# A change to a kernel

A Trainium2 kernel in raw Bass. Each change is traced through the code before it is run; then its result is given, and at the end why.

## The inputs

From the reference program:

~~~python
D_MODEL = 2048
BATCH = 1
SEQ = 512
DEPTH = 1
CHUNK = 64
N_MIXERS = 2
EPS = 1e-6
SSM_EXPAND = 2
D_INNER = SSM_EXPAND * D_MODEL
SSM_HEADDIM = 64
SSM_HEADS = D_INNER // SSM_HEADDIM
SSM_GROUPS = 8
SSM_HEADS_PER_GROUP = SSM_HEADS // SSM_GROUPS
SSM_STATE = 128
SSM_CONV = 4
SSD_CHUNK = CHUNK
CONV_DIM = D_INNER + 2 * SSM_GROUPS * SSM_STATE
SSM_IN = D_INNER + CONV_DIM + SSM_HEADS
DT_MIN = 1e-3
DT_MAX = 1e-1
POOL_EXPAND = 2
D_POOL = POOL_EXPAND * D_MODEL
POOL_WINDOWS = (2, 4, 8, 16)
POOL_GROUPS = len(POOL_WINDOWS)
POOL_GROUP_DIM = D_POOL // POOL_GROUPS
D_MIX = D_MODEL
D_RNN = D_MIX // 2
RNN_BLOCKS = 16
RNN_BLOCK = D_RNN // RNN_BLOCKS
CONV_WIDTH = 4
LRU_C = 8.0
MLA_HEADS = 8
QK_NOPE = 128
QK_ROPE = 64
V_HEAD = 128
D_ATT = MLA_HEADS * V_HEAD
Q_LORA = 512
KV_LORA = 512
ROPE_THETA = 10000.0
Q_BLOCK = 128
IN_SPLITS = (D_RNN, D_RNN, Q_LORA, KV_LORA, QK_ROPE, D_ATT)
D_IN = D_RNN + D_RNN + Q_LORA + KV_LORA + QK_ROPE + D_ATT
ADA_SCALE = 0.5
def setup_inputs(seed=0):
    out = dict(first_inputs(seed))
    for name, value in second_inputs(seed + 1).items():
        if name != "x":
            out[name + "_2"] = value
    return out
def setup_inputs(seed=0):
    import zlib
    import numpy as np
    out = dict(_drawn_inputs(seed))
    spreads = {}
    factors = {'ssm_conv_b': 5.634,
     'b_ada_2': 5.668,
     'conv_b_2': 8.0,
     'b_rg_a_2': 200.0,
     'b_rg_x_2': 64.0,
     'q_a_norm_2': 8.0,
     'w_uq_2': 3.723,
     'kv_a_norm_2': 8.0,
     'q_norm_nope_2': 8.0,
     'q_norm_rope_2': 8.0,
     'k_norm_nope_2': 8.0,
     'k_norm_rope_2': 8.0,
     'w_rg_a_2': 2.772}
    for name, (base, spread) in spreads.items():
        noise = np.random.default_rng([zlib.crc32(name.encode()), seed]).standard_normal(out[name].shape)
        drawn = base * np.exp(spread * noise) if base else spread * noise
        out[name] = __import__('jax').numpy.asarray(drawn.astype(out[name].dtype))
    for name, factor in factors.items():
        out[name] = (out[name] * factor).astype(out[name].dtype)
    return out
~~~

## The kernel

This version passes the check below. Parts that the changes do not touch are left out, as marked.

~~~python
from contextlib import ExitStack
import numpy as np
import concourse.bass as bass
from concourse import mybir
F32 = mybir.dt.float32
F32R = mybir.dt.float32r
I32 = mybir.dt.int32
ALU = mybir.AluOpType
ACT = mybir.ActivationFunctionType
AX_X = mybir.AxisListType.X
P = 128
SEQ = 512
NT = SEQ // P
D = 2048
KB = D // P
EPS = 1e-6
D_INNER = 4096
GROUPS = 8
HPG = 8
HD = 64
HEADS = GROUPS * HPG
STATE = 128
TAPS = 4
CONV_DIM = D_INNER + 2 * GROUPS * STATE
CONV_BLOCKS = CONV_DIM // P
GB = D_INNER // GROUPS // P
Q = P
NQ = SEQ // Q
RING = 4
UKT = 4
UCOL = 256
UNIT = UKT * UCOL
# ... lines 33 to 35 left out
DT_UNITS = KB // UKT
ADA = 3 * D
ADA_COLS = ADA // GROUPS
ROW_CONV_W = (0, 48, 128, 176)
ROW_LN, ROW_QA, ROW_KVA = 96, 112, 116
ROW_NORM = 224
# ... lines 42 to 47 left out
NOPE, ROPE, VH = 128, 64, 128
QH = NOPE + ROPE
PAIRS = ATT_HEADS // 2
LORA_KB = 4
COL_QKV, COL_KR, COL_GA = 2048, 3072, 3136
LRU_C = 8.0
SM_SCALE = float(QH) ** -0.5
SERIES_TO = 0.25
# ... lines 56 to 61 stand in the diff
L_OUT1 = 1 + GROUPS * (GU // RING + 2)
U_RNN = U_OUT1 + OUT_PANELS * OUT1_UPP
RNN_PANELS, QKV_PANELS, GA_PANELS = 8, 4, 4
U_QKV = U_RNN + RNN_PANELS * UPP
U_GA = U_QKV + QKV_PANELS * UPP
U_KR = U_GA + GA_PANELS * UPP
U_PAIR = U_KR + DT_UNITS
U_OUT2 = U_PAIR + PAIRS * 4
U_END = U_OUT2 + OUT_PANELS * OUT2_UPP
def landed_before(unit):
    return L_OUT1 + (unit - U_OUT1) // RING
LRU_STEPS = 18
PAIR_STEPS = 21
# ... lines 75 to 80 stand in the diff
    def done(self, instruction):
        instruction.then_inc(self.sem, 1)
        self.n += 1
    def wait(self, behind=0):
# ... lines 85 to 92 left out
def columns(ap, start, size):
    return ap[:, bass.ds(start, size)]
def build_program(nc, x, ln_g, final_g, ssm_w_in, ssm_conv_w, ssm_conv_b, ssm_dt_bias, ssm_a_log, ssm_d,
# ... lines 96 to 99 left out
    with ctx:
# ... lines 101 to 105 left out
        def sb(name, shape, dt=F32, scope=ctx):
            return scope.enter_context(nc.sbuf_tensor(name, shape, dt))
        cs_rows = nc.dram_tensor("cs_rows", (HEADS, SEQ), F32).ap()
        y_rows = nc.dram_tensor("y_rows", (D_INNER, SEQ), F32).ap()
        x1_rows = nc.dram_tensor("x1_rows", (SEQ, D), F32).ap()
        x1n_rows = nc.dram_tensor("x1n_rows", (SEQ, D), F32).ap()
        ada_part = nc.dram_tensor("ada_part", (P, ADA), F32).ap()
        ps = ctx.enter_context(nc.psum_tensor("ps", [P, 8, 512], F32))
        w_raw = sb("w_raw", [P, RING, UNIT])
# ... lines 115 to 118 left out
        cols = sb("cols", [P, 4 * P])
        ysq = sb("ysq", [P, SEQ])
        small = sb("small", [P, 64])
        yrs, x1ss, x1rs = small[:, 0:4], small[:, 4:8], small[:, 8:12]
# ... lines 123 to 130 stand in the diff
        dcol = sb("dcol", [P, HEADS // 2], F32, scope1)
        convc = sb("convc", [P, TAPS + 1, CONV_BLOCKS], F32, scope1)
        prep = sb("prep", [P, 3 * NT, HEADS], F32, scope1)
        silu_c = sb("silu_c", [P, KB], F32, scope1)
        th_c = sb("th_c", [P, KB], F32, scope1)
# ... lines 136 to 142 left out
        alog_b = sb("alog_b", [P, HEADS], F32, scope_x)
        dtv = [sb(f"dtv{i}", [P, NT, HEADS], F32, scope_x) for i in range(6)]
# ... lines 145 to 153 stand in the diff
        th = sb("th", [P, 2, 2, SEQ], F32, scope_g)
        csb = sb("csb", [P, 2, HPG, Q], F32, scope_g)
        seg = sb("seg", [P, HPG, Q], F32, scope_g)
        xdt = sb("xdt", [P, HPG, HD], F32, scope_g)
        xw = sb("xw", [P, HPG, HD], F32, scope_g)
        ytok = sb("ytok", [P, GB, P], F32, scope_g)
        state = sb("state", [P, HPG, HD], F32, scope_g)
        btok = sb("btok", [P, P], F32, scope_g)
        cbm = sb("cbm", [P, P], F32, scope_g)
        yt = sb("yt", [P, GB, SEQ], F32, scope_g)
        ytmp = sb("ytmp", [P, SEQ], F32, scope_g)
        gprep = sb("gprep", [P, 3 * NT, HPG], F32, scope_g)
        gconv = sb("gconv", [P, TAPS + 1, 6], F32, scope_g)
        gd = sb("gd", [P, GB], F32, scope_g)
        wa = sb("wa", [P, 2 * HPG], F32, scope_g)
        we = sb("we", [P, 2 * HPG], F32, scope_g)
        scope_g.close()
        scope1.close()
        gateb = sb("gateb", [P, D])
# ... lines 173 to 183 stand in the diff
        qkvc = sb("qkvc", [P, 2 * LORA_KB, SEQ], F32, scope2)
        scope_f = ExitStack()
# ... lines 186 to 193 left out
        c_hi = sb("c_hi", [P, 2 * LORA_KB, SEQ], F32R, scope_a)
        c_lo = sb("c_lo", [P, 2 * LORA_KB, SEQ], F32R, scope_a)
        q_tok = sb("q_tok", [P, NT, 2, QH], F32, scope_a)
        kv_tok = sb("kv_tok", [P, NT, 2, NOPE + VH], F32, scope_a)
        sqt = sb("sqt", [P, NT, 2, QH], F32, scope_a)
# ... lines 199 to 216 left out
        y2_hi = sb("y2_hi", [P, KB, SEQ], F32R, scope_z)
        y2_lo = sb("y2_lo", [P, KB, SEQ], F32R, scope_z)
        xo = sb("xo", [P, NT, TCOL], F32, scope_z)
        oo = sb("oo", [P, NT, TCOL], F32, scope_z)
# ... lines 221 to 252 left out
        unit_used = sem("unit_used")
# ... lines 254 to 267 left out
        z_acc_freed = sem("z_acc_freed")
        z_tanh_ready = sem("z_tanh_ready")
        conv_summed = sem("conv_summed")
# ... lines 271 to 284 left out
        yt_free = sem("yt_free")
# ... lines 286 to 289 left out
        ada_stored = sem("ada_stored")
# ... lines 291 to 294 left out
        y_in_landed = [sem(f"y_in_landed{i}") for i in range(2)]
        y_hi_ready = sem("y_hi_ready")
        y_lo_ready = sem("y_lo_ready")
        x_in_landed = sem("x_in_landed")
        d_bank_done = sem("d_bank_done")
        d_bank_freed = sem("d_bank_freed")
        x1_free = sem("x1_free")
# ... lines 302 to 377 left out
        x_tok = x[0].rearrange("(t p) n -> p t n", p=P)
        x1_tok = x1_rows.rearrange("(t p) n -> p t n", p=P)
# ... lines 380 to 387 left out
        def walk(eng, body, steps=None, per=0):
            body(0, False, True)
            with eng.Fori(1, GROUPS) as g:
                if steps:
                    steps.enter(g, per)
                body(g, True, True)
            if steps:
                steps.leave(GROUPS - 1, per)
            body(GROUPS, True, False)
        @block.sync
        def _(sp):
# ... lines 399 to 423 left out
            for u in range(DT_UNITS):
                sp.dma_start(unit_ap(w_raw, u, HEADS), w_in_rows[:, u * UKT:(u + 1) * UKT,
                             D_INNER + CONV_DIM:]).then_inc(raw_landed[u], 16)
            sp.wait_ge(unit_used, DT_UNITS)
            sp.wait_ge(cs_stored, 16)
            def body(g, prev, cur):
                if not cur:
                    return
                for u in range(GU):
# ... lines 433 to 435 left out
                    dst = unit_ap(w_raw, s)
                    src = w_in_rows[:, kq * UKT:(kq + 1) * UKT, :]
                    if p == 0:
                        loads = [(dst[:, :, h * P:(h + 1) * P], src,
                                  g * P + 2 * D_INNER + h * GROUPS * P, P) for h in range(2)]
                    elif p == 3:
                        loads = [(dst[:, k:k + 2, :], src[:, k:k + 2, :], g * GB * P, UCOL) for k in (2, 0)]
                    else:
                        at = (D_INNER if p < 3 else 0) + (p - 1) % 2 * UCOL
                        loads = [(dst, src, g * GB * P + at, UCOL)]
                    wait = sp.snap(g * GU + u + DT_UNITS - RING + 1) if prev else u + DT_UNITS - RING + 1
                    loads = [(to, rows_, sp.snap(at) if prev else at, n) for to, rows_, at, n in loads]
                    sp.wait_ge(lo_ready, wait)
                    for to, rows_, at, n in loads:
                        sp.dma_start(to, rows_[:, :, bass.ds(at, n)]).then_inc(raw_landed[s], 16)
                    if u < KB:
                        ada_at = sp.snap(g * ADA_COLS) if prev else 0
                        used = sp.snap(g * KB + u - 1) if prev else u - 1
                        if u >= 2 or prev:
                            sp.wait_ge(ada_used, used)
                        sp.dma_start(ada_raw[:, u % 2, :],
                                     w_ada_rows[:, u, bass.ds(ada_at, ADA_COLS)]
                                     ).then_inc(ada_landed[u % 2], 16)
            walk(sp, body)
            def load(unit, slot, view, src):
                sp.wait_ge(lo_ready, unit)
                sp.dma_start(view, src).then_inc(raw_landed[slot], 16)
# ... lines 463 to 480 stand in the diff
                for u in range(UPP):
                    n = unit + u - RING + 1
                    load(n if isinstance(n, int) else sp.snap(n), u % RING, unit_ap(w_raw, u % RING),
                         w2_rows[:, u * UKT:(u + 1) * UKT, bass.ds(at, UCOL)])
            load_panel(0, U_RNN, 0)
# ... lines 486 to 491 stand in the diff
            sp.dma_start(fgb[:], final_g.partition_broadcast(P)).then_inc(fgb_landed, 16)
            sp.dma_start(rt_i[:], positions_2[0].rearrange("(t p) -> p t", p=P),
# ... lines 494 to 501 left out
            with sp.Fori(1, RNN_PANELS) as i:
                load_panel(i, i * UPP + U_RNN, i * UCOL)
            with sp.Fori(0, QKV_PANELS) as i:
                load_panel(i, i * UPP + U_QKV, i * UCOL + COL_QKV)
            with sp.Fori(0, GA_PANELS) as i:
                load_panel(i, i * UPP + U_GA, i * UCOL + COL_GA)
            for u in range(DT_UNITS):
                load(U_KR + u - RING + 1, u, unit_ap(w_raw, u, ROPE),
# ... lines 510 to 512 left out
            with sp.Fori(0, PAIRS) as i:
                for u in range(4):
                    cols_, rows_ = (2 * QH, uq_rows) if u < 2 else (TCOL, ukv_rows)
                    n = sp.snap(i * 4 + (U_PAIR + u - RING + 1))
                    at = sp.snap(i * cols_)
                    load(n, u, tok_view(w_raw, u, cols_),
                         rows_[:, u % 2 * TKT:(u % 2 + 1) * TKT, bass.ds(at, cols_)])
            w_rows = w_out_2[0].rearrange("(k p) n -> p k n", p=P)
            def out2_units(i, us):
                fixed = isinstance(i, int)
                at = i * TCOL if fixed else sp.snap(i * TCOL)
                for u in us:
                    n = i * OUT2_UPP + (U_OUT2 + u - RING + 1)
                    load(n if fixed else sp.snap(n), u % RING, tok_view(w_raw, u % RING),
                         w_rows[:, u * TKT:(u + 1) * TKT, bass.ds(at, TCOL)])
            def out2_rest(i):
                fixed = isinstance(i, int)
                at = i * TCOL if fixed else sp.snap(i * TCOL)
                n = i + 1 if fixed else sp.snap(i + 1)
                sp.wait_ge(xo_free, n)
                sp.dma_start(xo[:], x1n_tok[:, :, bass.ds(at, TCOL)]).then_inc(xo_landed, 16)
                out2_units(i, range(RING, OUT2_UPP))
            out2_units(0, range(RING))
            sp.wait_ge(unit_used, U_OUT2)
            sp.wait_ge(head_read, ATT_HEADS)
            sp.sem_inc(xo_free, 1)
# ... lines 539 to 543 left out
        def _(pool):
# ... lines 545 to 561 left out
            pool.sem_inc(consts_made, 1)
# ... lines 563 to 565 left out
            nc.gpsimd.memset(xraw[:], 0.0).then_inc(pads_zeroed, 1)
            def load_cs(g, c):
                src = cs_rows[bass.ds(g * HPG, HPG), c * Q:(c + 1) * Q]
# ... lines 569 to 571 left out
            pool.sem_inc(yt_free, 1)
            def body(g, prev, cur):
                gp = g - 1
                if prev:
# ... lines 576 to 578 left out
                    if cur:
# ... lines 580 to 582 left out
                if cur:
                    pool.wait_ge(ada_used, g * KB + KB)
                    pool.dma_start(columns(ada_part, g * ADA_COLS, ADA_COLS), ada_acc[:]).then_inc(ada_stored, 16)
                if prev:
                    pool.wait_ge(yt_ready, gp * NQ + NQ)
                    pool.wait_ge(z_acc_freed, 2 * g)
                    nc.gpsimd.tensor_tensor(yt[:], yt[:], gz[:], ALU.mult).then_inc(gated, 1)
                    pool.wait_ge(gated, g)
                    pool.dma_start(y_rows[bass.ds(gp * GB * P, GB * P), :].rearrange("(b p) n -> p b n", p=P),
# ... lines 592 to 594 left out
                        st.wait()
                        st.done(nc.gpsimd.tensor_tensor(ysq[:], ysq[:], ytmp[:], ALU.add))
                        st.wait()
# ... lines 598 to 610 stand in the diff
            pool.sem_inc(gates_free, 1)
            with pool.Fori(0, RNN_BLOCKS) as j:
                pool.wait_ge(gates_free, j + 1)
                for kind, w in enumerate((w_rg_a_2, w_rg_x_2)):
                    for h in range(2):
                        pool.dma_start(wblk[h * 64:(h + 1) * 64, kind, h * 64:(h + 1) * 64],
                                       w[0, bass.ds(j * 2 + h, 1), :, :].rearrange("o i j -> (o i) j")
                                       ).then_inc(wblk_landed, 16)
            pool.wait_ge(unit_used, U_PAIR)
# ... lines 620 to 631 left out
            with pool.Fori(0, PAIRS) as g:
# ... lines 633 to 649 left out
                nc.gpsimd.tensor_tensor(qpe[:, :, :, 0:ROPE // 2], rt[0][:], rt[1][:], ALU.subtract)
# ... lines 651 to 654 left out
        def _(act):
# ... lines 656 to 667 left out
            def hi(g, u):
# ... lines 669 to 673 left out
                else:
                    act.wait_ge(raw_landed[s], (g * 7 + 1 + 2 + u // RING + u // (3 * UPP)) * 16)
                    act.wait_ge(unit_used, before - RING + 1)
                    n = UNIT
                nc.scalar.activation(w_hi[:, s, 0:n], w_raw[:, s, 0:n], ACT.Copy).then_inc(hi_ready, 1)
            for u in range(DT_UNITS):
                hi(None, u)
            for kb in range(KB):
                act.wait_ge(x_turned, kb + 1)
                nc.scalar.activation(hn_hi[:, kb, :], ps[:, kb % 8, :], ACT.Copy,
                                     scale=cols[:, ROW_LN + kb:ROW_LN + kb + 1]).then_inc(hn_hi_ready, 1)
            act.wait_ge(dt_abs_ready, 1)
            nc.scalar.activation(dtv[1][:], dtv[1][:], ACT.Exp, scale=-1.0)
# ... lines 687 to 691 left out
            def take_raw(g, j):
                act.wait_ge(unit_used, g * GU + (j + 1) * UPP + DT_UNITS)
                if not isinstance(g, int) or g:
                    act.wait_ge(conv_summed, g * 3)
                b = 2 * (j % 2)
                nc.scalar.activation(xraw[:, 2 * j:2 * j + 2, 3:], ps[:, b:b + 2, :], ACT.Copy
                                     ).then_inc(x_acc_freed, 1)
            def conv_tanh(g, j):
                act.wait_ge(conv_summed, g * 3 + j + 1)
                if j == 0 and (not isinstance(g, int) or g):
                    act.wait_ge(z_acc_freed, g * 2)
# ... lines 703 to 706 left out
            def z_tanh(g, j):
                act.wait_ge(unit_used, g * GU + (4 + j) * UPP + DT_UNITS)
                act.wait_ge(conv_done, g * 3 + 2 + j)
                b = 2 * (1 - j)
                nc.scalar.activation(th[:, 1 - j, :, :], ps[:, b:b + 2, :], ACT.Tanh, scale=0.5
# ... lines 712 to 717 left out
            def body(g, prev, cur):
                gp = g - 1
                for u in range(GU):
                    if cur:
                        hi(g, u)
                    if prev and u == 2:
# ... lines 724 to 756 stand in the diff
                act.wait_ge(x1t_landed[t], 16)
                nc.scalar.activation(xh[:, t, :], x1t[:, t, :], ACT.Square, accum_out=x1ss[:, t:t + 1]
# ... lines 759 to 769 left out
            for kb in range(KB):
                act.wait_ge(h_mod_ready, kb + 1)
                nc.scalar.activation(h_hi[:, kb, :], adab[:, kb % 4 * SEQ:(kb % 4 + 1) * SEQ], ACT.Copy
                                     ).then_inc(h_hi_ready, 1)
            act.wait_ge(lru_abs_ready, 1)
            nc.scalar.activation(le[1][:], le[1][:], ACT.Exp, scale=-1.0).then_inc(lru_exp_ready, 1)
# ... lines 776 to 780 left out
            def panels(part, unit, count, dst, lru=None):
                fb = part * 8
                with act.Fori(0, count) as i:
                    for u in range(UPP):
                        if u == UPP - 1:
                            act.wait_ge(f_bank_done, i + (part * 4 + 1))
                            nc.scalar.activation(dst[:, bass.ds(i * 2, 1), :], ps[:, 0:1, :], ACT.Copy
                                                 ).then_inc(f_bank_freed, 1)
                            act.wait_ge(unit_used, i * UPP + (unit + UPP))
                            nc.scalar.activation(dst[:, bass.ds(i * 2 + 1, 1), :], ps[:, 1:2, :], ACT.Copy
                                                 ).then_inc(f_bank_freed, 1)
                        split_hi(i * UPP + (unit + RING + u), u, i + (landed_before(unit) + 2))
# ... lines 793 to 795 left out
                        if u == 1:
                            act.wait_ge(gates_summed, i + (lru + 1))
                            nc.scalar.activation(lt[1][:], ps[:, 4, :], ACT.Tanh, bias=lc[:, 5:6], scale=0.5)
                            nc.scalar.activation(lt[2][:], ps[:, 5, :], ACT.Tanh, bias=lc[:, 6:7], scale=0.5
                                                 ).then_inc(gates_free, 1)
                            nc.scalar.activation(lt[3][:], gr[:, bass.ds(j, 1), :].rearrange("p o n -> p (o n)"),
                                                 ACT.Tanh, scale=0.5).then_inc(gates_ready, 1)
# ... lines 803 to 815 left out
            act.wait_ge(unit_used, U_PAIR)
# ... lines 817 to 830 left out
            def pair(g, prev, cur):
                gp = g - 1
                for k in range(8):
                    if cur and k in (2, 4):
                        to, n, r = (q_tok, 2 * QH, rsq) if k == 2 else (kv_tok, TCOL, rskv)
                        act.wait_ge(unit_used, g * 4 + (U_PAIR + k))
# ... lines 837 to 865 left out
                if cur:
# ... lines 867 to 870 left out
                    nc.scalar.activation(qpt[:], ps[:, 4, :], ACT.Copy).then_inc(qk_ready, 1)
# ... lines 872 to 876 left out
            act.wait_ge(unit_used, U_OUT2)
            for b in range(KB):
                src = xr[:, b, :] if b < 8 else ga[:, b - 8, :]
                nc.scalar.activation(y2_hi[:, b, :], src, ACT.Copy).then_inc(y2_hi_ready, 1)
            def out2_panel(i, last):
# ... lines 882 to 886 left out
                act.dma_start(out_tok[:, :, bass.ds(i * TCOL, TCOL)], oo[:]).then_inc(out_stored, 16)
# ... lines 888 to 890 left out
            act.wait_ge(out_stored, 16 * (OUT_PANELS + 1))
        @block.vector
        def _(dve):
# ... lines 894 to 903 left out
            nc.vector.tensor_copy(cols[:], ps[:, 7, :]).then_inc(cols_ready, 1)
# ... lines 905 to 921 left out
            def lo(g, u):
# ... lines 923 to 925 left out
                nc.vector.tensor_tensor(w_lo[:, s, 0:n], w_raw[:, s, 0:n], w_hi[:, s, 0:n].bitcast(F32),
                                        ALU.subtract).then_inc(lo_ready, 1)
# ... lines 928 to 930 left out
            dve.wait_ge(unit_used, DT_UNITS)
# ... lines 932 to 973 left out
            def ada_rows(g, k):
                dve.wait_ge(ada_landed[k % 2], (g * (KB // 2) + k // 2 + 1) * 16)
                if k == 0:
                    if not isinstance(g, int) or g:
                        dve.wait_ge(ada_stored, g * 16)
# ... lines 979 to 985 left out
            def conv(g, j):
# ... lines 987 to 992 left out
                for k in (2, 1, 0):
                    for b in range(2):
# ... lines 995 to 998 left out
                        if (k, b) == (0, 1):
                            tap.then_inc(conv_summed, 1)
# ... lines 1001 to 1007 left out
            def z_silu(g, j):
# ... lines 1009 to 1012 left out
                nc.vector.scalar_tensor_tensor(gz[:, 2 * j:2 * j + 2, :], th[:, 1 - j, :, :], 1.0,
                                               ps[:, b:b + 2, :], ALU.add, ALU.mult).then_inc(z_acc_freed, 1)
# ... lines 1015 to 1058 left out
            def chunk_skip(gp, c):
                dve.wait_ge(ytok_turned, gp * NQ + c + 1)
                if c == 0:
                    dve.wait_ge(yt_free, gp + 1)
# ... lines 1063 to 1067 left out
            def body(g, prev, cur):
# ... lines 1069 to 1071 left out
                    st.wait()
                for u in range(GU):
                    if cur:
# ... lines 1075 to 1080 stand in the diff
                        chunk_skip(gp, u // 3 - 2)
                    if prev and u in (3, 6, 9, 12):
# ... lines 1083 to 1088 stand in the diff
                        conv(g, 0)
                    if cur and u == 16:
                        conv(g, 1)
                    if cur and u == 17:
                        conv_silu(g, 0)
                        conv(g, 2)
                    if cur and u == 18:
                        conv_silu(g, 1)
# ... lines 1097 to 1135 stand in the diff
                dve.wait_ge(x1_std_ready, n)
                st.done(nc.vector.reciprocal(x1rs, x1rs))
# ... lines 1138 to 1144 left out
            st.done(nc.vector.tensor_tensor(shc, ps[:, 4, 0:KB], cols[:, ROW_SHIFT_B:ROW_SHIFT_B + KB], ALU.add))
            st.done(nc.vector.scalar_tensor_tensor(scc, ps[:, 5, 0:KB], 1.0, cols[:, ROW_SCALE_B:ROW_SCALE_B + KB],
# ... lines 1147 to 1157 left out
            for kb in range(KB + 1):
# ... lines 1159 to 1163 left out
                if kb:
                    dve.wait_ge(h_hi_ready, kb)
                    at = slice((kb - 1) % 4 * SEQ, ((kb - 1) % 4 + 1) * SEQ)
                    nc.vector.tensor_tensor(h_lo[:, kb - 1, :], adab[:, at], h_hi[:, kb - 1, :].bitcast(F32),
                                            ALU.subtract).then_inc(h_lo_ready, 1)
            dve.sem_inc(f_bank_freed, 2)
            for k in range(TAPS):
                st.done(nc.vector.tensor_copy(lconst[:, k, :], cols[:, ROW_CONV2_W + 8 * k:ROW_CONV2_W + 8 * k + 8]))
            st.done(nc.vector.tensor_copy(lconst[:, 4, :], cols[:, ROW_CONV2_B:ROW_CONV2_B + 8]))
            for k, at in ((5, ROW_RG_A), (6, ROW_RG_X)):
                st.done(nc.vector.tensor_scalar(lconst[:, k, :], cols[:, at:at + 8], 0.5, None, ALU.mult))
            lam = cols[:, ROW_LRU:ROW_LRU + 8]
# ... lines 1176 to 1251 left out
            def lru_logs(gb, n):
# ... lines 1253 to 1271 left out
                nc.vector.tensor_tensor(lt[4][:], lt[4][:], lt[5][:], ALU.subtract).then_inc(var_ready, 1)
# ... lines 1273 to 1291 left out
            dve.wait_ge(unit_used, U_PAIR)
# ... lines 1293 to 1300 left out
            dve.sem_inc(latent_var_ready, 1)
# ... lines 1302 to 1410 left out
            dve.sem_inc(z_bank_freed, NT)
            dve.wait_ge(y2_lo_ready, KB)
            dve.sem_inc(out_stored, 16)
            def out2_panel(i, last):
                for u in range(OUT2_UPP):
                    if u == OUT2_UPP - 1:
                        dve.wait_ge(xo_landed, i * 16 + 16)
                        dve.wait_ge(out_stored, i * 16 + 16)
                        for t in range(NT):
                            if t < NT - 1:
                                dve.wait_ge(z_bank_done, i * (NT - 1) + t + 1)
                            else:
                                dve.wait_ge(unit_used, i * OUT2_UPP + (U_OUT2 + OUT2_UPP))
# ... lines 1424 to 1428 left out
                        dve.sem_inc(xo_free, 1)
# ... lines 1430 to 1435 left out
        def _(pe):
# ... lines 1437 to 1454 left out
            def three(out_, a_hi, a_lo, b_hi, b_lo, start, stop):
                nc.tensor.matmul(out_, a_hi, b_hi, start=start, stop=False)
                nc.tensor.matmul(out_, a_hi, b_lo, start=False, stop=False)
                return nc.tensor.matmul(out_, a_lo, b_hi, start=False, stop=stop)
            for u in range(DT_UNITS):
# ... lines 1460 to 1468 left out
                mm.then_inc(unit_used, 1)
# ... lines 1470 to 1478 left out
            def project(g, u):
                p, kq = divmod(u, UPP)
                s = u % RING
                if kq == 0:
                    if p == 0:
                        if not isinstance(g, int) or g:
                            pe.wait_ge(z_acc_freed, g * 2)
# ... lines 1486 to 1488 left out
                for k in range(UKT):
                    kb = kq * UKT + k
                    for n in range(2):
                        w = [unit_ap(r, s)[:, k, n * P:(n + 1) * P] for r in (w_hi, w_lo)]
                        mm = three(ps[:, 2 * (p % 2) + n, :], *w, hn_hi[:, kb, :], hn_lo[:, kb, :],
                                   kb == 0, kb == KB - 1)
                mm.then_inc(unit_used, 1)
# ... lines 1496 to 1525 left out
            def body(g, prev, cur):
                gp = g - 1
                for u in range(GU):
                    if cur:
                        project(g, u)
                    if prev and u in (1, 4, 7, 10):
                        chunk_turn(gp, u // 3)
                    if prev and u in (3, 6, 9, 12):
# ... lines 1534 to 1542 stand in the diff
                        freed(t)
# ... lines 1544 to 1565 stand in the diff
                    for b in range(KB):
                        mm = nc.tensor.matmul(ps[:, 4 + k, b:b + 1], adab[:, b * P:(b + 1) * P], ones[:, 0:1],
                                              start=True, stop=True)
                else:
                    pe.wait_ge(d_bank_freed, NT * (OUT_PANELS + 1))
# ... lines 1571 to 1584 left out
            def panels(part, unit, count, lru=None):
                with pe.Fori(0, count) as i:
                    for u in range(UPP):
                        pe.wait_ge(lo_ready, i * UPP + (unit + u + 1))
                        for n in range(2):
                            if u == 0:
                                pe.wait_ge(f_bank_freed, i * 2 + (part * 8 + n + 1))
                            for k in range(UKT):
                                kb = u * UKT + k
                                w = [unit_ap(r, u)[:, k, n * P:(n + 1) * P] for r in (w_hi, w_lo)]
                                mm = three(ps[:, n, :], *w, h_hi[:, kb, :], h_lo[:, kb, :],
# ... lines 1596 to 1598 left out
                        mm.then_inc(unit_used, 1)
# ... lines 1600 to 1612 left out
            for u in range(DT_UNITS):
# ... lines 1614 to 1620 left out
                mm.then_inc(unit_used, 1)
# ... lines 1622 to 1633 left out
            pe.sem_inc(pe_turned, 1)
            pe.wait_ge(kpt_ready, 1)
            pe.wait_ge(c_lo_ready, 2 * LORA_KB)
# ... lines 1637 to 1666 left out
            def pair(g, prev, cur):
# ... lines 1668 to 1671 left out
                for k in range(10):
                    if cur and k < 4:
                        half = k % 2
# ... lines 1675 to 1683 stand in the diff
                    if prev and k == 7:
                        head_sum(gp, 0)
                    if prev and k >= 2:
                        turn_prob(gp, k - 2)
                if cur:
# ... lines 1689 to 1697 left out
                if cur:
# ... lines 1699 to 1706 left out
            with pe.Fori(1, PAIRS) as g:
                pair(g, True, True)
            pair(PAIRS, True, False)
# ... lines 1710 to 1716 stand in the diff
        "ssm_norm_g", "ssm_w_out", "c_2", "positions_2", "w_ada_2", "b_ada_2", "w_in_2", "conv_w_2", "conv_b_2",
        "w_rg_a_2", "b_rg_a_2", "w_rg_x_2", "b_rg_x_2", "lru_lambda_2", "q_a_norm_2", "w_uq_2", "kv_a_norm_2",
# ... lines 1719 to 1732 left out
~~~

## The check

Each version is built for the chip and then run in the instruction-level simulator with its race detector on. The run must end, and the outputs must be finite and agree with the reference within bounds. A version can fail by a data race, a semaphore race, a deadlock, NaN or inf, wrong values, a read of memory that it has not written, or a refusal by the build. The simulator fills memory that was never written with NaN and refuses most reads of bytes that still belong to an earlier tile.

## Change 1, to the kernel above

~~~diff
--- before.py
+++ after.py
@@ -56,6 +56,7 @@
 NEG = -1.0e30
 TKT, TCOL = 2, 512
 OUT1_UPP = D_INNER // P // TKT
+Y_HALF = D_INNER // P // 2
 OUT2_UPP = KB // TKT
 OUT_PANELS = D // TCOL
 U_OUT1 = DT_UNITS + GROUPS * GU
@@ -75,6 +76,7 @@
 ROUND = 1.5 * 2 ** 23
 PI32 = 3.1415925
 TURN = (6.28125, 2.0 ** -9 - 2.0 ** -16, 2 * np.pi - 6.28125 - 2.0 ** -9 + 2.0 ** -16)
+LAST_SCAN = (3, 4, 5, 7, 8, 10, 11, 13)
 class Steps:
     def __init__(self, eng, sem):
         self.eng, self.sem, self.n, self.base = eng, sem, 0, 0
@@ -123,8 +125,12 @@
         rsq, rskv, krs = small[:, 12:16], small[:, 16:20], small[:, 20:24]
         shc, scc = small[:, 24:40], small[:, 40:56]
         scope1 = ExitStack()
+        ada_raw = sb("ada_raw", [P, 2, ADA_COLS], F32, scope1)
+        ada_acc = sb("ada_acc", [P, ADA_COLS], F32, scope1)
+        sb("kept_later", [P, 64], F32, scope1)
         hn_hi = sb("hn_hi", [P, KB, SEQ], F32R, scope1)
         hn_lo = sb("hn_lo", [P, KB, SEQ], F32R, scope1)
+        xraw = sb("xraw", [P, 6, 3 + SEQ], F32, scope1)
         tri = sb("tri", [P, P], F32, scope1)
         halves = sb("halves", [2, P], F32, scope1)
         d2 = sb("d_pairs", [2, HEADS // 2], F32, scope1)
@@ -145,9 +151,6 @@
         cs_t = sb("cs_t", [HEADS, SEQ], F32, scope_x)
         scope_x.close()
         scope_g = ExitStack()
-        ada_raw = sb("ada_raw", [P, 2, ADA_COLS], F32, scope_g)
-        ada_acc = sb("ada_acc", [P, ADA_COLS], F32, scope_g)
-        xraw = sb("xraw", [P, 6, 3 + SEQ], F32, scope_g)
         bct = sb("bct", [P, 2, SEQ], F32, scope_g)
         xst = sb("xst", [P, GB, SEQ], F32, scope_g)
         gz = sb("gz", [P, GB, SEQ], F32, scope_g)
@@ -173,11 +176,15 @@
         rope_t = sb("rope_t", [P, 2, NT, ROPE // 2])
         lconst = sb("lconst", [P, 8, RNN_BLOCKS])
         scope_o = ExitStack()
-        y_hi = sb("y_hi", [P, D_INNER // P, SEQ], F32R, scope_o)
-        y_lo = sb("y_lo", [P, D_INNER // P, SEQ], F32R, scope_o)
+        y_parts = [[sb(f"y_{what}{i}", [P, Y_HALF, SEQ], F32R, scope_o) for what in ("hi", "lo")]
+                   for i in range(1)]
         y_in = sb("y_in", [P, 2, 2, SEQ], F32, scope_o)
+        y_parts += [[sb(f"y_{what}{i}", [P, Y_HALF, SEQ], F32R, scope_o) for what in ("hi", "lo")]
+                    for i in range(1, 2)]
         x1p = sb("x1p", [P, NT, TCOL], F32, scope_o)
         scope_o.close()
+        def y_block(b, low):
+            return y_parts[b // Y_HALF][low][:, b % Y_HALF, :]
         scope2 = ExitStack()
         xr = sb("xr", [P, RNN_BLOCKS, SEQ], F32, scope2)
         ga = sb("ga", [P, RNN_BLOCKS, SEQ], F32, scope2)
@@ -463,18 +470,43 @@
             def tok_view(ring, slot, n=TCOL):
                 return ring[:, slot, 0:TKT * n].rearrange("p (k n) -> p k n", k=TKT)
             w_rows = ssm_w_out[0].rearrange("(k p) n -> p k n", p=P)
-            sp.wait_ge(yt_free, GROUPS + 1)
-            sp.sem_inc(x1_free, 16)
-            with sp.Fori(0, OUT_PANELS) as i:
-                at = sp.snap(i * TCOL)
-                for u in range(OUT1_UPP):
-                    n = sp.snap(i * OUT1_UPP + (U_OUT1 + u - RING + 1))
-                    load(n, u % RING, tok_view(w_raw, u % RING),
+            def out1_units(i, us):
+                fixed = isinstance(i, int)
+                at = i * TCOL if fixed else sp.snap(i * TCOL)
+                for u in us:
+                    n = i * OUT1_UPP + (U_OUT1 + u - RING + 1)
+                    load(n if fixed else sp.snap(n), u % RING, tok_view(w_raw, u % RING),
                          w_rows[:, u * TKT:(u + 1) * TKT, bass.ds(at, TCOL)])
-                    if u == OUT1_UPP // 2:
-                        n = sp.snap(i * 16 + 16)
-                        sp.wait_ge(x1_free, n)
-                        sp.dma_start(x1p[:], x_tok[:, :, bass.ds(at, TCOL)]).then_inc(x_in_landed, 16)
+            def load_y(j):
+                if j >= 2:
+                    sp.wait_ge(y_lo_ready, 2 * (j - 1))
+                sp.dma_start(y_in[:, j % 2, :, :], y_rows[j * 2 * P:(j + 1) * 2 * P, :].rearrange(
+                    "(b p) n -> p b n", p=P)).then_inc(y_in_landed[j % 2], 16)
+            def load_x1(i):
+                fixed = isinstance(i, int)
+                at = i * TCOL if fixed else sp.snap(i * TCOL)
+                n = i * 16 + 16
+                sp.wait_ge(x1_free, n if fixed else sp.snap(n))
+                sp.dma_start(x1p[:], x_tok[:, :, bass.ds(at, TCOL)]).then_inc(x_in_landed, 16)
+            out1_units(0, range(RING))
+            sp.wait_ge(conv_summed, 3 * GROUPS)
+            sp.wait_ge(yt_free, GROUPS)
+            for j in range(Y_HALF // 2):
+                load_y(j)
+                if j >= RING:
+                    out1_units(0, (j,))
+            for j in range(Y_HALF // 2, Y_HALF):
+                load_y_wait = j == Y_HALF // 2
+                if load_y_wait:
+                    sp.wait_ge(yt_free, GROUPS + 1)
+                    sp.sem_inc(x1_free, 16)
+                load_y(j)
+                out1_units(0, (j,))
+            load_x1(0)
+            with sp.Fori(1, OUT_PANELS) as i:
+                out1_units(i, range(OUT1_UPP // 2))
+                load_x1(i)
+                out1_units(i, range(OUT1_UPP // 2, OUT1_UPP))
             w2_rows = w_in_2[0].rearrange("(k p) n -> p k n", p=P)
             def load_panel(i, unit, col):
                 at = col if isinstance(col, int) else sp.snap(col)
@@ -486,6 +518,7 @@
             sp.wait_ge(unit_used, U_RNN)
             sp.wait_ge(x1_free, 16 * (OUT_PANELS + 1))
             sp.dma_start(gateb[:], b_ada_2[0, 2 * D:].partition_broadcast(P)).then_inc(gateb_landed, 16)
+            sp.wait_ge(ada_stored, 16 * GROUPS)
             sp.dma_start(adab[:], ada_part[:, 0:D]).then_inc(adab_landed, 16)
             for t in range(NT):
                 sp.dma_start(x1t[:, t, :], x1_rows[t * P:(t + 1) * P, :]).then_inc(x1t_landed[t], 16)
@@ -598,13 +631,6 @@
                     pool.wait_ge(y_stored, g * 16)
                     pool.sem_inc(yt_free, 1)
             walk(pool, body, st, 2 * GB)
-            pool.wait_ge(unit_used, U_OUT1)
-            pool.wait_ge(ada_stored, 16 * GROUPS)
-            for j in range(D_INNER // P // 2):
-                if j >= 2:
-                    pool.wait_ge(y_lo_ready, 2 * (j - 1))
-                pool.dma_start(y_in[:, j % 2, :, :], y_rows[j * 2 * P:(j + 1) * 2 * P, :].rearrange(
-                    "(b p) n -> p b n", p=P)).then_inc(y_in_landed[j % 2], 16)
             pool.wait_ge(h_lo_ready, KB)
             nc.gpsimd.memset(wblk[:], 0.0).then_inc(wblk_zeroed, 1)
             pool.wait_ge(wblk_zeroed, 1)
@@ -724,33 +750,45 @@
                         z_tanh(gp, 1)
                     if prev and u in (3, 6, 9, 12):
                         chunk_exps(gp, u // 3 - 1)
+                    if not cur and u in LAST_SCAN:
+                        j = LAST_SCAN.index(u)
+                        y_hi(j)
+                        out1_hi(0, j)
                     if cur and u in (5, 10, 14):
                         take_raw(g, {5: 0, 10: 1, 14: 2}[u])
                     if cur and u in (16, 17, 18):
                         conv_tanh(g, u - 16)
                     if cur and u == 19:
                         z_tanh(g, 0)
-            walk(act, body)
             def split_hi(unit, slot, landed):
                 act.wait_ge(raw_landed[slot], landed * 16)
                 act.wait_ge(unit_used, unit - RING + 1)
                 nc.scalar.activation(w_hi[:, slot, :], w_raw[:, slot, :], ACT.Copy).then_inc(hi_ready, 1)
+            def out1_hi(i, u):
+                split_hi(i * OUT1_UPP + (U_OUT1 + u), u % RING,
+                         i * (OUT1_UPP // RING) + (landed_before(U_OUT1) + 1 + u // RING))
+            def y_hi(j):
+                for b in (2 * j, 2 * j + 1):
+                    if b % 2 == 0:
+                        act.wait_ge(y_in_landed[j % 2], 16 * (j // 2 + 1))
+                    if b == 0:
+                        act.wait_ge(unit_used, U_OUT1)
+                    nc.scalar.activation(y_block(b, 0), y_in[:, j % 2, b % 2, :], ACT.Copy,
+                                         scale=cols[:, ROW_NORM + b:ROW_NORM + b + 1]).then_inc(y_hi_ready, 1)
+            walk(act, body)
             act.wait_ge(yt_free, GROUPS + 1)
-            act.wait_ge(unit_used, U_OUT1)
+            for j in range(Y_HALF // 2, Y_HALF):
+                y_hi(j)
+                out1_hi(0, j)
             act.wait_ge(ysq_mean_ready, 1)
             nc.scalar.activation(yrs, yrs, ACT.Sqrt).then_inc(ysq_std_ready, 1)
             for u in range(RING):
-                split_hi(U_OUT1 + u, u, landed_before(U_OUT1) + 1)
-            for b in range(D_INNER // P):
-                j = b // 2
-                if b % 2 == 0:
-                    act.wait_ge(y_in_landed[j % 2], 16 * (j // 2 + 1))
-                nc.scalar.activation(y_hi[:, b, :], y_in[:, j % 2, b % 2, :], ACT.Copy,
-                                     scale=cols[:, ROW_NORM + b:ROW_NORM + b + 1]).then_inc(y_hi_ready, 1)
-            with act.Fori(0, OUT_PANELS) as i:
-                for u in range(OUT1_UPP):
-                    split_hi(i * OUT1_UPP + (U_OUT1 + RING + u), u % RING,
-                             i * (OUT1_UPP // RING) + (landed_before(U_OUT1) + 2 + u // RING))
+                out1_hi(1, u)
+            act.wait_ge(d_bank_freed, 2 * NT)
+            act.dma_start(x1_tok[:, :, 0:TCOL], x1p[:]).then_inc(x1_free, 16)
+            with act.Fori(1, OUT_PANELS) as i:
+                for u in range(RING, OUT1_UPP + RING):
+                    out1_hi(i, u)
                 act.wait_ge(d_bank_freed, i * NT + 2 * NT)
                 act.dma_start(x1_tok[:, :, bass.ds(i * TCOL, TCOL)], x1p[:]).then_inc(x1_free, 16)
             for t in range(NT):
@@ -1075,6 +1113,9 @@
                         lo(g, u)
                     if prev and u == 2:
                         z_silu(gp, 1)
+                        if not cur:
+                            dve.wait_ge(z_acc_freed, 2 * GROUPS)
+                            dve.sem_inc(d_bank_freed, NT)
                     if cur and u < KB:
                         ada_rows(g, u)
                     if prev and u in (6, 9, 12, 15):
@@ -1083,6 +1124,9 @@
                         chunk_prepare(gp, u // 3 - 1)
                     if prev and u in (5, 8, 11, 14):
                         chunk_collect(gp, (u - 5) // 3)
+                    if not cur and u in LAST_SCAN:
+                        y_lo(LAST_SCAN.index(u))
+                        out1_lo(0, LAST_SCAN.index(u))
                     if cur and u == 15:
                         conv_constants(g)
                         st.wait()
@@ -1097,39 +1141,48 @@
                     if cur and u == 19:
                         conv_silu(g, 2)
                         z_silu(g, 0)
-            walk(dve, body, st, 46)
             def split_lo(unit, slot):
                 dve.wait_ge(hi_ready, unit + 1)
                 nc.vector.tensor_tensor(w_lo[:, slot, :], w_raw[:, slot, :], w_hi[:, slot, :].bitcast(F32),
                                         ALU.subtract).then_inc(lo_ready, 1)
+            def out1_lo(i, u):
+                split_lo(i * OUT1_UPP + (U_OUT1 + u), u % RING)
+            def y_lo(j):
+                for b in (2 * j, 2 * j + 1):
+                    dve.wait_ge(y_hi_ready, b + 1)
+                    nc.vector.scalar_tensor_tensor(y_block(b, 1), y_in[:, j % 2, b % 2, :],
+                                                   cols[:, ROW_NORM + b:ROW_NORM + b + 1],
+                                                   y_block(b, 0).bitcast(F32), ALU.mult, ALU.subtract
+                                                   ).then_inc(y_lo_ready, 1)
             def mean_eps(out_, in_, n, eps=EPS):
                 return nc.vector.tensor_scalar(out_, in_, 1.0 / n, eps, ALU.mult, ALU.add)
+            walk(dve, body, st, 46)
+            for j in range(Y_HALF // 2, Y_HALF):
+                y_lo(j)
+                out1_lo(0, j)
             dve.wait_ge(ysq_summed, 1)
             mean_eps(yrs, ps[:, 4, 0:NT], D_INNER, 4 * EPS).then_inc(ysq_mean_ready, 1)
             dve.wait_ge(ysq_std_ready, 1)
             nc.vector.reciprocal(yrs, yrs).then_inc(yrs_ready, 1)
             dve.wait_ge(yrs_ready, 1)
-            dve.sem_inc(d_bank_freed, NT)
-            for u in range(RING):
-                split_lo(U_OUT1 + u, u)
-            for b in range(D_INNER // P):
-                dve.wait_ge(y_hi_ready, b + 1)
-                nc.vector.scalar_tensor_tensor(y_lo[:, b, :], y_in[:, b // 2 % 2, b % 2, :],
-                                               cols[:, ROW_NORM + b:ROW_NORM + b + 1],
-                                               y_hi[:, b, :].bitcast(F32), ALU.mult, ALU.subtract
-                                               ).then_inc(y_lo_ready, 1)
-            with dve.Fori(0, OUT_PANELS) as i:
-                for u in range(OUT1_UPP):
-                    if u == OUT1_UPP - 1:
-                        dve.wait_ge(x_in_landed, i * 16 + 16)
-                        for t in range(NT):
-                            if t < NT - 1:
-                                dve.wait_ge(d_bank_done, i * (NT - 1) + t + 1)
-                            else:
-                                dve.wait_ge(unit_used, i * OUT1_UPP + (U_OUT1 + OUT1_UPP))
-                            nc.vector.scalar_tensor_tensor(x1p[:, t, :], ps[:, t, :], yrs[:, t:t + 1], x1p[:, t, :],
-                                                           ALU.mult, ALU.add).then_inc(d_bank_freed, 1)
-                    split_lo(i * OUT1_UPP + (U_OUT1 + RING + u), u % RING)
+            def x1_panel(i):
+                dve.wait_ge(x_in_landed, i * 16 + 16)
+                for t in range(NT):
+                    if t < NT - 1:
+                        dve.wait_ge(d_bank_done, i * (NT - 1) + t + 1)
+                    else:
+                        dve.wait_ge(unit_used, i * OUT1_UPP + (U_OUT1 + OUT1_UPP))
+                    nc.vector.scalar_tensor_tensor(x1p[:, t, :], ps[:, t, :], yrs[:, t:t + 1], x1p[:, t, :],
+                                                   ALU.mult, ALU.add).then_inc(d_bank_freed, 1)
+            for u in range(RING - 1):
+                out1_lo(1, u)
+            x1_panel(0)
+            out1_lo(1, RING - 1)
+            with dve.Fori(1, OUT_PANELS) as i:
+                for u in range(RING, OUT1_UPP + RING):
+                    if u == OUT1_UPP + RING - 1:
+                        x1_panel(i)
+                    out1_lo(i, u)
             def rstd(n):
                 dve.wait_ge(x1_squared, NT * n)
                 mean_eps(x1rs, x1ss, D).then_inc(x1_mean_ready, 1)
@@ -1534,9 +1587,9 @@
                         chunk_sum(gp, u // 3 - 1)
                     if prev and u in (5, 8, 11, 14):
                         chunk_turn_back(gp, (u - 5) // 3)
-            walk(pe, body)
+                    if not cur and u in LAST_SCAN:
+                        out1_unit(0, LAST_SCAN.index(u))
             def tok_unit(unit_wait, slot, n, lhs, kb0, first, last, freed=None, done=None):
-                a_hi, a_lo = lhs
                 pe.wait_ge(lo_ready, unit_wait)
                 for t in range(NT):
                     if first and freed is not None:
@@ -1544,22 +1597,30 @@
                     at = slice(t * P, (t + 1) * P)
                     for k in range(TKT):
                         w = [r[:, slot, k * n:(k + 1) * n] for r in (w_hi, w_lo)]
-                        mm = three(ps[:, t, 0:n], a_hi[:, kb0 + k, at], a_lo[:, kb0 + k, at], *w,
+                        mm = three(ps[:, t, 0:n], *(a(kb0 + k)[:, at] for a in lhs), *w,
                                    first and k == 0, last and k == TKT - 1)
                     if last and done is not None and t < NT - 1:
                         mm.then_inc(done, 1)
                 mm.then_inc(unit_used, 1)
+            def blocks(tensors):
+                return [lambda b, a=a: a[:, b, :] for a in tensors]
+            def out1_unit(i, u):
+                pe.wait_ge(y_lo_ready, (u + 1) * TKT)
+                tok_unit(i * OUT1_UPP + (U_OUT1 + u + 1), u % RING, TCOL,
+                         [lambda b: y_block(b, 0), lambda b: y_block(b, 1)], u * TKT,
+                         u == 0, u == OUT1_UPP - 1,
+                         lambda t: pe.wait_ge(d_bank_freed, i * NT + t + 1), d_bank_done)
+            walk(pe, body)
             pe.wait_ge(yt_free, GROUPS + 1)
             for t in range(NT):
                 mm = nc.tensor.matmul(ps[:, 4, t:t + 1], ysq[:, t * P:(t + 1) * P], ones[:, 0:1],
                                       start=True, stop=True)
             mm.then_inc(ysq_summed, 1)
-            with pe.Fori(0, OUT_PANELS) as i:
+            for u in range(Y_HALF // TKT, OUT1_UPP):
+                out1_unit(0, u)
+            with pe.Fori(1, OUT_PANELS) as i:
                 for u in range(OUT1_UPP):
-                    pe.wait_ge(y_lo_ready, (u + 1) * TKT)
-                    tok_unit(i * OUT1_UPP + (U_OUT1 + u + 1), u % RING, TCOL, (y_hi, y_lo), u * TKT,
-                             u == 0, u == OUT1_UPP - 1,
-                             lambda t: pe.wait_ge(d_bank_freed, i * NT + t + 1), d_bank_done)
+                    out1_unit(i, u)
             for k in range(3):
                 pe.wait_ge(adab_landed, 16 * (k + 1))
                 if k < 2:
@@ -1675,9 +1736,9 @@
                         if k == 2:
                             pe.wait_ge(q_read, g + 1)
                         if k < 2:
-                            tok_unit(g * 4 + (U_PAIR + k + 1), k, 2 * QH, (c_hi, c_lo), half * TKT, half == 0, half == 1)
+                            tok_unit(g * 4 + (U_PAIR + k + 1), k, 2 * QH, blocks((c_hi, c_lo)), half * TKT, half == 0, half == 1)
                         else:
-                            tok_unit(g * 4 + (U_PAIR + k + 1), k, TCOL, (c_hi, c_lo), LORA_KB + half * TKT,
+                            tok_unit(g * 4 + (U_PAIR + k + 1), k, TCOL, blocks((c_hi, c_lo)), LORA_KB + half * TKT,
                                      half == 0, half == 1)
                     if prev and k < 8:
                         score(gp, k)
@@ -1710,7 +1771,7 @@
             with pe.Fori(0, OUT_PANELS) as i:
                 for u in range(OUT2_UPP):
                     pe.wait_ge(y2_lo_ready, (u + 1) * TKT)
-                    tok_unit(i * OUT2_UPP + (U_OUT2 + u + 1), u % RING, TCOL, (y2_hi, y2_lo), u * TKT,
+                    tok_unit(i * OUT2_UPP + (U_OUT2 + u + 1), u % RING, TCOL, blocks((y2_hi, y2_lo)), u * TKT,
                              u == 0, u == OUT2_UPP - 1,
                              lambda t: pe.wait_ge(z_bank_freed, i * NT + t + 1), z_bank_done)
 _INS = ["x", "ln_g", "final_g", "ssm_w_in", "ssm_conv_w", "ssm_conv_b", "ssm_dt_bias", "ssm_a_log", "ssm_d",
~~~

### Trace

1. Hunks in order.
- Constants: `Y_HALF` = 16, `LAST_SCAN` = (3,4,5,7,8,10,11,13).
- SBUF: `ada_raw`, `ada_acc` and `xraw` move from `scope_g` to `scope1`, where a 256-byte `kept_later` is added. `y_hi`/`y_lo` split into two halves with `y_in` between them.
- sync: the w_out loads of panel 0 are unrolled; `load_y` replaces the pool's y loads; `load_x1` is split out; `sp.wait_ge(ada_stored, 16 * GROUPS)` is added before the `adab` load.
- pool: the waits on `unit_used` and `ada_stored` and the y loads are removed.
- act, dve, pe: half of output panel 0 moves into the last scan pass, on `w_hi`/`w_lo`, PSUM banks 0-3, `y_hi_ready`, `y_lo_ready`, `d_bank_freed`.
- pe: `tok_unit` takes accessors, through `blocks` or `y_block`.

2. Layout, in bytes from the start of `scope1`. `ada_raw` is 2·768·4 = 6144, so 0-6144. `ada_acc` is 6144-9216, `kept_later` 9216-9472, `hn_hi` 9472-42240, `hn_lo` 42240-75008, `xraw` (6·515·4 = 12360) 75008-87368. After `scope1.close()`: `gateb` is 0-8192, `rope_t` (2·4·32·4) 8192-9216, and `lconst` is 256 bytes if `RNN_BLOCKS` is 8, as the 8-column copies into it imply, so 9216-9472. Then `y_parts[0]` falls on `hn_hi` and `hn_lo` exactly, `y_in` on 75008-83200 inside `xraw`, and the second y half starts at 83200. Two new overlaps need closing: y against hn/xraw, and `gateb` against `ada_raw`/`ada_acc`. `scope_g` shrinks by what `scope1` gains, less 256 bytes; parts of `scope_x` are left out, so its peak cannot be formed.

3. Can the early y writes hit live data? `y_hi(0)` has `act.wait_ge(unit_used, U_OUT1)`, so every projection reading `hn_hi`/`hn_lo` is complete. `y_lo` follows through `y_hi_ready`. `y_in` is loaded after `sp.wait_ge(conv_summed, 3 * GROUPS)`; that increment sits on the last tap (0,1) of conv, the same count that `take_raw` uses before overwriting `xraw`. These close.

4. Are the y rows in DRAM in time? `yt_free` starts at 1 and gains 1 per stored group, so 8 means groups 0-6 are stored. Loads j = 0..7 read rows 0-2047, groups 0-3. Loads j = 8..15 follow `sp.wait_ge(yt_free, GROUPS + 1)`, all groups. Slot j % 2 is reused after `y_lo_ready` ≥ 2(j-1); for j = 2 that is 2, both blocks of load 0. Correct.

5. PSUM in the last pass. Projections already use banks 0-3 beside the scan, and `z_silu(gp, 1)` reads b = 0,1. dve waits for `z_acc_freed` 16 and only then does `dve.sem_inc(d_bank_freed, NT)`. `out1_unit(0,0)` waits for t+1 = 1..4. The `ysq` matmul with start=True uses bank 4, so its zero region leaves the open groups in 0-3 alone. The scan's own bank numbers are left out. Nothing printed conflicts.

6. Counts. Panel 0: `out1_hi(0,u)` waits for L_OUT1+1+u//4 landings per slot; u = 4 gives +2. Panel 1's first units come before the loop; then i = 1 covers u = 4..19 and i = 3 reaches U_OUT1+67, which is unit 3 of U_RNN. dve emits the same order. `d_bank_freed` 8 precedes the first store; at i = 1 it is 12, at i = 3 it is 20. `x1_free` runs 16, 32, …, 80, and sync's last wait is 80. All agree.

7. Deadlock? At u = 3 act runs `chunk_exps(0)` before `y_hi(0)`, dve runs `chunk_prepare(0)` before `y_lo(0)`, and pe runs `chunk_sum(0)` before `out1_unit(0,0)`. At u = 5 collect and turn-back also come first. Units and y for j ≤ 7 are loaded before sync waits for `yt_free` 9, so the scan can end. Later `load_x1(1)` waits for 32: unit (1,7)'s load needs `lo_ready` through (1,3), which dve issues after `x1_panel(0)`; that needs only panel 0 and `load_x1(0)`. No cycle.

8. Writes to the second half and to `x1p` come after `yt_free` 9 on act and sync; the group's yt store is complete, hence the scan's buffers have been consumed. `y_hi`, `y_lo` and `out1_unit` are defined before `walk` runs each body, so the names resolve. Operands are SBUF and PSUM tensors starting at partition 0, legal for their engines.

9. Now the removed `pool.wait_ge(ada_stored, 16 * GROUPS)`. In pool's body for g = 7: `pool.dma_start(columns(ada_part, ...), ada_acc[:]).then_inc(ada_stored, 16)`, an asynchronous read of 6144-9216. dve's waits stop at `g * 16` = 112 for g = 7. Who waits for 128 before those bytes are rewritten? Sync does: wait `unit_used` U_RNN, wait `x1_free` 80, `sp.dma_start(gateb[:], ...)`, and only then `sp.wait_ge(ada_stored, 16 * GROUPS)`. The `gateb` load writes 0-8192, so it overwrites bytes 6144-8192 of `ada_acc` before the wait. The wait covers the `adab` read of `ada_part`, not this write.

10. Is that store ordered some other way? `unit_used`, `x1_free` and `yt_free` derive from y data. Pool waits for `y_stored`, a different DMA issued later on its queue. The Trainium skill's DMA page says a later descriptor's completion on one engine and queue means an earlier one has finished reading, so silicon probably is safe; but the same page says the ordering an author has is the completion semaphore, and that nothing orders DMAs across engines. Whether the race detector credits same-queue read order is not shown. Lines 592-594 and 576-582 are left out; a wait for 128 there would be needed to close it. In the earlier layout the explicit pool wait preceded the y loads and so everything after. `ada_raw` under `gateb` is safe: dve consumed it long before, as `ada_used` gates the store.

11. Weighing. Schedule counts, banks, slots and DRAM order hold. One printed pair lacks a semaphore: the last `ada_acc` store against the `gateb` load, on bytes 6144-8192. Values would still be right because of the long delay between them, so the failure, if credited, is a reported data race. The forecast is a data race, with considerable doubt over queue order in the detector.

Verdict before the run: it fails with a data race (chance of passing: 42 in 100).

### Result

The version passed the check.

## Why change 1 passed

A near version failed with a data race:

~~~text
RaceCondition: Single-core race (core 0)
READ(hn_lo) without proper synchronization with prior op WRITE(y_in) that updates y_in_landed0 to 16, but this READ only waited on y_in_landed0 >= 0. The prior op is SDMA packets on HWDGE queue of SP (qSPDynamicHW) engines 0,1,2,3,4,5,6,7,8,9,10,11,12,13,14,15 (#383 on engine 0).
Prior Instruction I-511 :  SP DMACopy wait:S[yt_free]>=8 out=[dt.float32@y_in_set:[[2048, 128], [512, 2], [1, 512]]] in=[dt.float32@y_rows_set:[[512, 128], [65536, 2], [1, 512]]] queue=qSPDynamicHW mode=Copy oob_is_err=True cce_op=AluOpType.bypass single_packet=False ant_dge_precooked=True  update:S[y_in_landed0]+=16
[cut]
~~~

From that version to this one:

~~~diff
--- before.py
+++ after.py
@@ -128,5 +128,5 @@
         ada_raw = sb("ada_raw", [P, 2, ADA_COLS], F32, scope1)
         ada_acc = sb("ada_acc", [P, ADA_COLS], F32, scope1)
-        sb("kept_later", [P, 80], F32, scope1)
+        sb("kept_later", [P, 64], F32, scope1)
         hn_hi = sb("hn_hi", [P, KB, SEQ], F32R, scope1)
         hn_lo = sb("hn_lo", [P, KB, SEQ], F32R, scope1)
~~~

The easiest break was `y_in` landing under the last projections. Sync's first y load waits for `conv_summed` 24 and `yt_free` 8, not for `unit_used`. `conv(g, 2)` runs at u == 17, but units up to 19 still read `hn_lo`. So `y_in` may overlap `xraw`, never `hn_lo`.

`sb("kept_later", [P, 64], F32, scope1)` secures that. It is 256 bytes, as `lconst` is if `RNN_BLOCKS` is 8; `hn_hi` then starts at 9472, as the first y half does. `hn_lo` ends at 75008, where `y_in` begins. The y halves meet `hn_hi`/`hn_lo` only after `act.wait_ge(unit_used, U_OUT1)`.

With 80 columns, 320 bytes, `hn_lo` ends at 75072, so `y_in` covers its last 64 bytes. The message names a read of `hn_lo` against the `y_in` write of I-511, which had waited on `yt_free`>=8; the reader is cut off, likely a projection matmul. The deciding rule, that a write and a read of bytes shared under two names must be ordered, here by a wait, comes from the code's layout and the message.

On a chip. No chip run of this version is shown, and a pass in the simulator leaves that open.

The trace in hindsight. The forecast was wrong, and steps 10 and 11 went wrong; the waits and bytes that step 9 lists are right. Steps 10 and 11 treated the last `ada_acc` store against the `gateb` load as unordered. Pool issues that store in body 7 and the y store in body 8, then runs `pool.wait_ge(y_stored, g * 16)` and `pool.sem_inc(yt_free, 1)`. Sync waits for `yt_free` 9 long before `gateb`. Step 10 itself cited the DMA page: when a later descriptor on a queue of one engine completes, earlier ones have finished reading. Both stores span 128 partitions, so likely all 16 engines, and only a finished read is needed here. The closing chain was printed, except for the line that increments `y_stored`; step 10 instead held the author to a semaphore on that very DMA, and its claim that a wait for 128 would be needed is false. The pass does not show whether the detector credits this chain or a wait in the lines left out.

Step 2, which counts two new overlaps, and step 9 overlooked that `rope_t` covers `ada_acc` bytes 8192 to 9216; its writers are not printed. Steps 2 and 3 placed `y_in` correctly, but did not say that the boundary with `hn_lo` has no slack.

To carry over. When scopes are re-laid so that a buffer is filled early, add up byte offsets and compare each new neighbour with the exact wait of its first writer. For overwriting a DMA's source, a later completed DMA on the same queue and engines shows its reads finished.
